# Adaptive-norm transformer block with windowed grouped-query attention and gated feed-forward

A Trainium2 kernel in Tile, and a series of changes to it. Each change is traced through the code, then its result is given.

The kernel runs one conditioned transformer block over 1024 tokens in two halves of 512: attention, gates, output projection and a gated feed-forward. Most weights arrive in `raw` tiles by DMA, ScalarE copies them to a high part, VectorE or GpSimd subtracts to get a low part, and TensorE multiplies the parts in three matmuls per slice. The feed-forward forms each of 22 row blocks from the seven block products of `STEPS`, where bank `a` collects steps 0, 2, 4 and 6, bank `b` step 1 and bank `c` steps 3 and 5. `prepare` works through the units of `order` part by part, two parts to a unit, `run_chain` issues the sums that build `T1` to `T4`, and `evict` takes results out of PSUM. Tile adds the semaphores from the tile accesses; inside `with tc.manual_schedule():` the engines keep the order of the code.

## The inputs

The reference program's inputs, by name, type and shape:

~~~text
x: float32 [1, 1024, 1024]
c: float32 [1, 1024]
w_ada: float32 [1, 1024, 6144]
b_ada: float32 [1, 6144]
norm1_g: float32 [1, 1024]
w_in: float32 [1, 1024, 3840]
gm_v_g: float32 [1, 512]
gm_w_s: float32 [1, 8, 128, 128]
gm_b_s: float32 [1, 8, 128]
q_norm_g: float32 [1, 64]
k_norm_g: float32 [1, 64]
attn_sink: float32 [1, 8]
w_a: float32 [1, 512, 1024]
w_b: float32 [1, 512, 1024]
w_o: float32 [1, 1024, 1024]
norm2_g: float32 [1, 1024]
w_ffn_in: float32 [1, 1024, 5632]
w_ffn_out: float32 [1, 2816, 1024]
~~~

## The kernel

This version passes the check below. Parts that the changes do not touch are left out, as marked.

~~~python
from contextlib import ExitStack
import concourse.bass as bass
import concourse.tile as tile
from concourse import mybir
from concourse.masks import make_identity
from concourse._compat import with_exitstack
F32 = mybir.dt.float32
F32R = mybir.dt.float32r
BF16 = mybir.dt.bfloat16
AF = mybir.ActivationFunctionType
ALU = mybir.AluOpType
AX = mybir.AxisListType
PSUM = bass.MemoryType.PSUM
P = 128
D = 1024
S = 1024
KT = D // P
HALF = 512
NT = HALF // P
NB = S // P
GW = 512
GROUPS = 8
HD = 64
NH = 8
NKV = 2
QPK = NH // NKV
DFF = 2816
NF = DFF // P
EPS = 1e-6
NEG = -1e30
UNIT = 1024
FA, FB, FC = 2, 1, 4
PLAIN_GATES = 2
# ... lines 34 to 56 left out
):
# ... lines 58 to 60 left out
        def __init__(self, eng):
            self.eng = eng
        def __getattr__(self, name):
            f = getattr(self.eng, name)
            def call(*args, **kw):
                ins = f(*args, **kw)
                if in_order[0]:
                    tc.keep_in_program_order(ins)
                return ins
            return call
    V, A, G, T = (Engine(e) for e in (nc.vector, nc.scalar, nc.gpsimd, nc.tensor))
    pool = lambda name, bufs=1, **kw: tc.tile_pool(name=name, bufs=bufs, **kw)
# ... lines 73 to 78 left out
    dram = ctx.enter_context(tc.tile_pool(name="dram", bufs=1, space=bass.MemoryType.DRAM))
    psum = ctx.enter_context(pool("psum", 4, space=PSUM))
    n_names = [0]
    def nm(s):
        n_names[0] += 1
        return f"{s}_{n_names[0]}"
    def mm_bank():
        return psum.tile([P, 512], F32, tag="mm", name=nm("mm"))
    def at_bank():
        return psum.tile([P, 512], F32, tag="at", name=nm("at"))
    def tmp(dt=F32):
        return t2.tile([P, 512], dt, tag="t2", name=nm("t2"))
    def stream(tag):
        return t2.tile([P, 512], F32, tag=tag, name=nm(tag), bufs=2)
    def midt(dt, shape):
        return mid.tile([P, 2048], dt, tag="mid", name=nm("mid")).rearrange(
            "p (a b) -> p a b", a=shape
        )
    def hid():
        return hpool.tile([P, 2048], F32R, tag="h", name=nm("h")).rearrange(
            "p (a b) -> p a b", a=4
        )
    def sm(n, name):
        return small.tile([P, n], F32, tag=name, name=nm(name))
    def load(dst, src):
        tc.keep_in_program_order(nc.sync.dma_start(dst, src))
    def store(dst, src):
        nc.gpsimd.dma_start(dst, src)
    def after(ins, prev):
        if prev is not None:
            tc.add_manual_dep(
                ins.ins, prev.ins.name,
                mybir.DependencyInfo(mybir.DependencyClass.NoSync, mybir.DependencyReason.DATA),
                reason="issue order")
        return ins
    def raw_unit(src):
        r = wpool.tile([P, UNIT], F32, tag="raw", name=nm("raw"))
        load(r, src)
        return r
    def unit(src, eng=None, raw=None):
        r = raw if raw is not None else raw_unit(src)
        h = wpool.tile([P, UNIT], F32R, tag="wh", name=nm("wh"))
        l = wpool.tile([P, UNIT], F32R, tag="wl", name=nm("wl"))
        A.copy(h, r)
        (eng or V).tensor_tensor(l, r, h.bitcast(F32), op=ALU.subtract)
        return h, l
    def mm3(out, a, b, first, last):
        T.matmul(out, a[0], b[0], start=first, stop=False)
        T.matmul(out, a[0], b[1], start=False, stop=False)
        T.matmul(out, a[1], b[0], start=False, stop=last)
    ident = const.tile([P, P], F32, tag="ident", name="ident")
    make_identity(nc, ident)
    identr = const.tile([P, P], F32R, tag="identr", name="identr")
    V.tensor_copy(identr, ident)
    ones = const.tile([P, P], F32, tag="ones", name="ones")
    V.memset(ones, 1.0)
    zeros = const.tile([P, P], F32R, tag="zeros", name="zeros")
    V.tensor_scalar(zeros, ones, 0.0, None, op0=ALU.mult)
    nhalf = const.tile([P, 16], F32, tag="nhalf", name="nhalf")
    V.memset(nhalf, -0.5)
    epsc = const.tile([P, 1], F32, tag="epsc", name="epsc")
    V.memset(epsc, EPS)
    cc = const.tile([P, 72], F32, tag="cc", name="cc")
    bada, g1c, g2c, bsT = cc[:, :48], cc[:, 48:56], cc[:, 56:64], cc[:, 64:72]
    base = const.tile([P, 48], F32, tag="base", name="base")
    def load_cond():
        crow = wpool.tile([P, UNIT], F32, tag="raw", name="crow")[0:1, :]
        load(crow, c.unsqueeze(0))
        load(cc, cols)
        return crow
    def silu_rows(crow):
        pcs = [at_bank() for _ in range(2)]
        for i, pc in enumerate(pcs):
            T.matmul(pc, ones[0:1, :], crow[:, i * 512 : (i + 1) * 512], start=True, stop=True)
        return pcs
    def silu_cond(pcs):
        for i, pc in enumerate(pcs):
            A.activation(silu_c[:, i * 512 : (i + 1) * 512], pc, AF.Silu)
    mod = const.tile([P, 48], F32, tag="mod", name="mod")
    acc_mod = const.tile([P, 48], F32, tag="acc_mod", name="acc_mod")
    SH1, SC1, GT1, SH2, SC2, GT2 = (8 * i for i in range(6))
    def ada_base():
        for sc, g in ((SC1, g1c), (SC2, g2c)):
            V.scalar_tensor_tensor(out=base[:, sc : sc + 8], in0=bada[:, sc : sc + 8], scalar=1.0,
                                   in1=g, op0=ALU.add, op1=ALU.mult)
        V.tensor_scalar(base[:, GT1:SH2], bada[:, GT1:SH2], 0.5, None, op0=ALU.mult)
    def ada_dot(r, col, cast=None):
        c1 = slice(col, col + 1)
        V.scalar_tensor_tensor(
# ... lines 168 to 187 left out
    x1d = dram.tile([D, S], F32, tag="x1d", name="x1d")
    hd = dram.tile([2, D, HALF], F32, tag="hd", name="hd")
    cd = dram.tile([P, D], F32, tag="cd", name="cd")
    pd = dram.tile([2, KT, 2, P, HALF], F32, tag="pd", name="pd")
    md = dram.tile([2, PLAIN_GATES * P, HALF], F32, tag="md", name="md")
    NP = NF // 2
    wS = dram.tile([NP, P, 4 * HALF], F32, tag="wS", name="wS")
    tA = dram.tile([NP, P, 4 * HALF], F32, tag="tA", name="tA")
    tB = dram.tile([NP, P, 4 * HALF], F32, tag="tB", name="tB")
# ... lines 197 to 199 left out
    silu_c = apool.tile([P, D], F32, tag="silu_c", name="silu_c")
    rows = apool.tile([P, GW + 2 * HD + NH], F32, tag="rows", name="rows")
    vgain, gq, gk = rows[:, :GW], rows[:, GW : GW + HD], rows[:, GW + HD : GW + 2 * HD]
    sinkb = rows[:, GW + 2 * HD :]
    gqk = apool.tile([P, HD], F32, tag="gqk", name="gqk")
    nsink = apool.tile([P, NH], F32, tag="nsink", name="nsink")
    bias = apool.tile([P, NH, 384], BF16, tag="bias", name="bias")
    def attention_constants():
        load(rows, rowv.partition_broadcast(P))
        tc.keep_in_program_order(V.scalar_tensor_tensor(
            out=gqk, in0=gq, scalar=HD ** -0.5, in1=gk, op0=ALU.mult, op1=ALU.mult))
        V.tensor_scalar(nsink, sinkb, -1.0, None, op0=ALU.mult)
# ... lines 212 to 219 left out
    def build_bias(d0, d1, heads):
        for h in heads:
            V.scalar_tensor_tensor(
                out=bias[:, h, :], in0=d0, scalar=-(2.0 ** -(h + 1)), in1=d1, op0=ALU.mult,
                op1=ALU.add,
            )
    kbuf = apool.tile([P, 2, NKV, 5 * P], F32R, tag="kbuf", name="kbuf")
    def open_bank(bank, one, zero):
        T.matmul(bank, zero, one.unsqueeze(1).to_broadcast([P, 4, P]), start=True, stop=False)
    def keep_going(bank, one, zero, n):
        for _ in range(n):
            T.matmul(bank, zero, one.unsqueeze(1).to_broadcast([P, 4, P]), start=False, stop=False)
    def rstd(sums, n, r):
        ms = sm(5, "ms")
        V.tensor_scalar(ms[:, :n], sums, 1.0 / D, EPS, op0=ALU.mult, op1=ALU.add)
        G.tensor_tensor(r[:, :n], ms[:, :n], nhalf[:, :n], op=ALU.pow)
    def col_rstd(ss, n, r):
        pt = at_bank()
        for i in range(n):
            T.matmul(pt[:, i : i + 1], ss[:, i * P : (i + 1) * P], ones[:, 0:1], start=True, stop=True)
        rstd(pt[:, :n], n, r)
    def spread(r, n):
        bc = at_bank()
        for i in range(n):
            T.matmul(bc[:, i * P : (i + 1) * P], r[:, i : i + 1].to_broadcast([P, P]), ident,
                     start=True, stop=True)
        return bc[:, : n * P]
    def ss_tile():
        return small.tile([P, 640], F32, tag="ss", name=nm("ss"), bufs=1)
    rcol = [const.tile([P, 5], F32, tag=f"rcol{i}", name=f"rcol{i}") for i in range(4)]
    def sumsq(src, first, ss):
        if first:
            A.activation(ss, src, AF.Square)
        else:
            q = tmp()
            A.activation(q, src, AF.Square)
            V.tensor_tensor(ss, ss, q, op=ALU.add)
    def modulate(src, rb, k, sc, sh, hH, hL, dst):
        shift = mod[:, sh + k : sh + k + 1]
        V.scalar_tensor_tensor(out=dst, in0=src, scalar=mod[:, sc + k : sc + k + 1], in1=rb,
                               op0=ALU.mult, op1=ALU.mult)
        A.activation(hH, dst, AF.Identity, bias=shift)
        V.scalar_tensor_tensor(out=hL, in0=dst, scalar=shift, in1=hH.bitcast(F32),
                               op0=ALU.add, op1=ALU.subtract)
    def split(src, dh, dl, eng=None):
        A.copy(dh, src)
        (eng or V).tensor_tensor(dl, src, dh.bitcast(F32), op=ALU.subtract)
    def kv_norms(banks, n):
        ms = sm(10, "kms")
        i = 0
# ... lines 270 to 282 left out
    def v_tile(ps):
        vt = attp.tile([P, 2, P], F32R, tag="vt", name=nm("vt"), bufs=5)
        for h in range(NKV):
            split(ps[:, h * HD : (h + 1) * HD], vt[:, h, h * HD : (h + 1) * HD],
                  vt[:, h, (1 - h) * HD : (2 - h) * HD])
        return vt
    def k_scale(ps, r, kd):
        for h in range(NKV):
            V.scalar_tensor_tensor(
                out=kd[:, h, 0, :], in0=ps[:, h * HD : (h + 1) * HD], scalar=r[:, h : h + 1],
                in1=gqk, op0=ALU.mult, op1=ALU.mult,
            )
        V.tensor_copy(kd[:, :, 1, :], kd[:, :, 0, :])
# ... lines 296 to 315 left out
    def q_mult(q, r):
        q3 = q.rearrange("p (h d) -> p h d", d=HD)
        V.tensor_tensor(q3, q3, r.unsqueeze(2).to_broadcast([P, NH, HD]), op=ALU.mult)
    def q_split(q):
        q3 = q.rearrange("p (h d) -> p h d", d=HD)
        out = []
        for g in range(2):
            qg = q3[:, g * 4 : g * 4 + 4, :]
            qhl = attp.tile([P, 512], F32R, tag="pt", name=nm("qhl"), bufs=6)
# ... lines 325 to 335 left out
    def window(b, koff):
        lo = max(b - 1, 0)
        hi = min(b + 1, NB - 1)
        return lo - koff, hi - lo + 1, (lo - b + 1) * P
    act = [None]
    def scores(b, koff, kv, qs):
# ... lines 342 to 346 left out
        for j in range(QPK):
# ... lines 348 to 351 left out
            lb = attp.tile([P, 384], F32, tag="lb", name=nm("lb"), bufs=8)[:, :n]
# ... lines 353 to 366 left out
    def normalise(lbs, es, den):
        V.tensor_tensor(den, den, es, op=ALU.add)
        V.reciprocal(den, den)
        for j in range(QPK):
            V.tensor_scalar(lbs[j], lbs[j], den[:, j : j + 1], None, op0=ALU.mult)
    def transposed(lbs):
        pts = []
        for c in range(0, lbs[0].shape[-1], P):
# ... lines 375 to 377 left out
            pH = attp.tile([P, 512], F32R, tag="pt", name=nm("pH"), bufs=6)
            pL = attp.tile([P, 512], F32R, tag="pt", name=nm("pL"), bufs=6)
# ... lines 380 to 397 left out
    EARLY = 6
# ... lines 399 to 401 left out
    def open_ffn():
        apool_ctx.close()
        fp = ffn_ctx.enter_context(pool("ffn"))
        fps.append(fp)
        for part in range(2):
            t = fp.tile([P, 2048], F32R, tag=f"b22{'hl'[part]}", name=nm("first"))
            firsts[part] = t
    def first_unit(i):
        r = raw_unit(w_gate[EARLY - 2 + i])
        h, l = (firsts[p][:, i * UNIT : (i + 1) * UNIT] for p in range(2))
        A.copy(h, r)
        V.tensor_tensor(l, r, h.bitcast(F32), op=ALU.subtract)
        return h, l
# ... lines 415 to 423 left out
    def ada_late(r, col, row):
        V.scalar_tensor_tensor(out=r, in0=r, scalar=1.0, in1=row, op0=ALU.mult, op1=ALU.mult,
                               accum_out=acc_mod[:, col : col + 1])
        if col % 4 == 3:
# ... lines 428 to 434 left out
            else:
                V.tensor_tensor(mod[:, b], acc_mod[:, b], bada[:, b], op=ALU.add)
    def ada_next(n, row=None):
        for _ in range(n):
            col = ada_queue.pop(0)
            ada_late(raw_unit(w_ada2[col - GT1]), col, silu_c if row is None else row)
    def ada_load():
        r = midt(F32, 2)
        for i in range(2):
            col = ada_queue.pop(0)
            load(r[:, i, :], w_ada2[col - GT1])
            ada_loaded.append((r[:, i, :], col))
    def x_rows(hf, k):
        return xT[k * P : (k + 1) * P, hf * HALF : (hf + 1) * HALF]
    def half(hf):
        base = hf * NT
        koff = 0 if hf == 0 else NT - 1
        if hf == 0:
# ... lines 453 to 485 left out
            wq, wk = ([wpool.tile([P, UNIT], F32R, tag=x, name=nm(x)) for x in ("wh", "wl")]
# ... lines 487 to 507 left out
        for k in range(KT):
            if hf == 0:
# ... lines 510 to 537 left out
                if src is not None:
                    raw = raw_unit(src)
                    w_next = [wpool.tile([P, UNIT], F32R, tag=x, name=nm(x)) for x in ("wh", "wl")]
# ... lines 541 to 618 left out
        for b in range(3):
            w = 512 if hf == 0 and b < 2 else 256
            r = attp.tile([P, 512], F32, tag="pt", name=nm("kraw"), bufs=6)
# ... lines 622 to 636 left out
        due = [0]
        def prepare(eng=G):
            if srcs:
                units.append(unit(srcs.pop(0), eng))
        def begin_unit():
            r = raw_unit(srcs.pop(0))
            h, l = (wpool.tile([P, UNIT], F32R, tag=x, name=nm(x)) for x in ("wh", "wl"))
            A.copy(h, r)
            units.append((h, l))
            return lambda: V.tensor_tensor(l, r, h.bitcast(F32), op=ALU.subtract)
        def prepare_due():
            for _ in range(due[0]):
                prepare()
            due[0] = 0
        def gate_part(wg, pg, ks):
            for k in ks:
                kc = slice(k * P, (k + 1) * P)
                mm3(pg, (wg[0][:, kc], wg[1][:, kc]),
                    (hH[k // 4][:, k % 4, :], hL[k // 4][:, k % 4, :]), k == 0, k == KT - 1)
        def gate(wg):
            pg = mm_bank()
            gate_part(wg, pg, range(KT))
            return pg
        def u_filler(k, ts):
# ... lines 661 to 671 left out
            if k % 2 and ts[-1] == NT - 1:
                due[0] += 1
        def gate_filler(i, ks):
            if ks[0] == 0:
                gates0.append(mm_bank())
            gate_part(units[4 + i], gates0[i], ks)
            if ks[-1] == KT - 1 and i < 2:
                due[0] += 1
        fillers = [(u_filler, k, (t, t + 1)) for k in range(KT) for t in (0, 2)]
        fillers += [(gate_filler, i, (k, k + 1)) for i in range(4) for k in range(0, KT, 2)]
        def fill(n):
            for _ in range(n):
                if fillers:
                    f = fillers.pop(0)
                    f[0](*f[1:])
# ... lines 687 to 698 left out
        kdt = mid.tile([P, 2048], F32, tag="mid", name=nm("kd")).rearrange(
# ... lines 700 to 719 left out
        def q_step(s):
            i, kv = work[s]
            return scores(base + i, koff, kv, qs[i // 2][:, (i % 2) * 8 : (i % 2) * 8 + 8, :])
# ... lines 723 to 809 left out
        def gate_act(pg):
            sg = tmp()
            A.activation(sg, pg, AF.Tanh, scale=0.5)
            return sg
# ... lines 814 to 900 left out
    Q = HALF
    def fpt(name):
        return fps[0].tile([P, 2048], F32R, tag=name, name=nm(name)).rearrange("p (a b) -> p a b", a=4)
    def split_low(src, h, l):
        V.tensor_tensor(l, src, h.bitcast(F32), op=ALU.subtract)
    def split2(src, h, l):
        A.copy(h, src)
        split_low(src, h, l)
    def pool_dma(dst, src):
        nc.gpsimd.dma_start(dst, src)
    def dma(dst, src):
        nc.sync.dma_start(dst, src)
    def wtiles(n=UNIT):
        h = wpool.tile([P, UNIT], F32R, tag="wh", name=nm("wh"))
        l = wpool.tile([P, UNIT], F32R, tag="wl", name=nm("wl"))
        return h[:, :n], l[:, :n]
    gblk = {}
    tokens, tokens_late, tokens_raw = [], [], []
    def tokens_begin():
# ... lines 920 to 923 left out
        gblk.update(T1=(t1h, t1l), T2=(t2h, t2l), B22=(b22h, b22l))
        def low(name, src, k):
            h, l = gblk[name]
            V.tensor_tensor(l[:, k, :], src[:, k, :], h[:, k, :].bitcast(F32), op=ALU.subtract)
        def t1_sum(k):
            V.tensor_tensor(x0[:, k, :], m0[:, k, :], x0[:, k, :], op=ALU.subtract)
            A.copy(t1h[:, k, :], x0[:, k, :])
        def t2_sum(k):
            V.scalar_tensor_tensor(out=x0[:, k, :], in0=x1[:, k, :], scalar=shift(k + 4),
                                   in1=x0[:, k, :], op0=ALU.add, op1=ALU.add)
            A.copy(t2h[:, k, :], x0[:, k, :])
            A.activation(b22h[:, k, :], x1[:, k, :], AF.Identity, bias=shift(k + 4))
        def t34_sum(q, k):
            m = (m0, m1)[q]
            V.scalar_tensor_tensor(out=m[:, k, :], in0=x0[:, k, :], scalar=shift(k + 4 * q),
                                   in1=m[:, k, :], op0=ALU.subtract, op1=ALU.subtract)
        def t34_split(name, m, k):
            if k == 0:
                gblk[name] = (midt(F32R, 4), midt(F32R, 4))
            A.copy(gblk[name][0][:, k, :], m[:, k, :])
        def b22_low(k):
            V.scalar_tensor_tensor(out=b22l[:, k, :], in0=x1[:, k, :], scalar=shift(k + 4),
                                   in1=b22h[:, k, :].bitcast(F32), op0=ALU.add, op1=ALU.subtract)
# ... lines 947 to 963 left out
    def run_tokens(n):
        for _ in range(n):
            if tokens:
                tokens.pop(0)()
    GD = range(PLAIN_GATES, KT)
    ga_raw, gb_raw, gunits = {}, {}, {}
    gsum = []
    def load_ga(d):
        if d < KT:
            ga_raw[d] = raw_unit(w_ga[d])
    def load_gb(d):
        if d < KT:
            gb_raw[d] = raw_unit(w_gb[d])
    def gate_sums(d, u):
        if d < KT:
            if not gsum:
                gsum.append(fps[0].tile([P, UNIT], F32, tag="ru", name="gsum"))
# ... lines 981 to 989 left out
    def gate_source(d, u):
        return (ga_raw[d], gsum[0], gsum[0], gb_raw[d][:, Q:])[u] if u else ga_raw[d]
    def gate_high(d, u):
        if d < KT:
            gunits[d, u] = wtiles(UNIT if u < 3 else Q)
            A.copy(gunits[d, u][0], gate_source(d, u))
    def gate_low(d, u):
        if d < KT:
            split_low(gate_source(d, u), *gunits[d, u])
            if u == 3:
                load_ga(d + 2)
    STEPS = ((0, 0, "B11", "a", True), (0, 1, "B21", "b", True), (1, 0, "T2", "a", False),
             (1, 1, "T1", "c", True), (2, 1, "T3", "a", False), (2, 0, "B22", "c", False),
             (3, 0, "T4", "a", False))
    def multiply(w, part, t, o, first):
        for k in range(4):
            ks = slice(part * Q + k * P, part * Q + (k + 1) * P)
            h, l = w[0][:, ks], w[1][:, ks]
            x, y = t[0][:, k, :], t[1][:, k, :]
            for j, (p, q) in enumerate(((h, x), (h, y), (l, x))):
                T.matmul(o, p, q, start=first and k + j == 0, stop=k == 3 and j == 2,
                         skip_group_check=True)
    def gate_products(hH, hL):
        gblk["B11"], gblk["B21"] = ((hH[q], hL[q]) for q in range(2))
        merged, m_split = [], []
        in_order[0] = True
        def load_p(d):
            out = {}
            if d < KT:
                for hf in (0, 1):
                    for g in (0, 1):
                        t = out[hf, g] = stream("xs" if hf else "hs")
                        load(t, pd[hf, d, g])
            return out
        def merge(s, p):
            V.scalar_tensor_tensor(out=s, in0=s, scalar=1.0, in1=p, op0=ALU.add, op1=ALU.mult)
# ... lines 1026 to 1029 left out
        for d in GD:
            banks = {}
            for i, (u, part, t, b, first) in enumerate(STEPS):
                if first:
                    banks[b] = mm_bank() if b == "a" else at_bank()
                multiply(gunits[d, u], part, gblk[t], banks[b], first)
                bank = banks[b]
                copies = i in (0, 2, 3)
                if i == 0:
                    s = tmp()
                    A.copy(s, bank)
                elif i == 2:
                    v = tmp()
                    A.copy(v, bank)
                elif i == 3:
                    c22 = tmp()
                    A.copy(c22, bank)
                if i == 0:
# ... lines 1048 to 1069 left out
                if d == KT - 1:
                    if i == 2:
                        mH, mL = [hid(), hid()], [hid(), hid()]
                    if 2 <= i < 6:
                        for k in range(2 * i - 4, min(2 * i - 2, KT - 1)):
                            split(merged[0][k // 4][:, k % 4, :], mH[k // 4][:, k % 4, :],
                                  mL[k // 4][:, k % 4, :])
# ... lines 1077 to 1080 left out
                if (d, i) == (GD[0], 5):
                    for hf in range(2):
                        merged.append([midt(F32, 4), midt(F32, 4)])
                        pool_dma(merged[hf][0][:, :PLAIN_GATES, :],
                                 md[hf].rearrange("(a p) t -> p a t", p=P))
# ... lines 1086 to 1095 left out
                elif i == 6:
                    c21 = tmp()
                    A.activation(c21, bank, AF.Tanh, scale=-0.5)
                    merge(c21, ps[1, 1])
# ... lines 1100 to 1104 left out
    def out_projection(hf, m, m_next):
        mH, mL = m
        if hf == 1:
            h2[0] = [[hid(), hid()], [hid(), hid()]]
            dst = h2[0]
            x1B.extend([midt(F32, 4), midt(F32, 4)])
            h2m.extend([midt(F32, 4), midt(F32, 4)])
        else:
            out = [[midt(F32R, 4), midt(F32R, 4)] for _ in range(2)]
            cond = midt(F32, 2)[:, 0, :]
            load(cond, cd)
        ss = ss_tile()[:, :HALF]
        def second_norm(k):
            xk = stream("hs")
            load(xk, x1d[k * P : (k + 1) * P, :HALF])
            hi, lo = (t[k // 4][:, k % 4, :] for t in dst)
            modulate(xk, rb, k, SC2, SH2, hi, lo, h2m[k // 4][:, k % 4, :])
        for d in range(KT):
            wo = wo_units.pop(0)
            if d + 2 < KT:
                wo_units.append(unit(w_o[d + 2]))
            elif hf == 0:
                wo_units.append(unit(w_o[d + 2 - KT]))
            elif d == KT - 1:
                raw1 = raw_unit(w_gate[1])
                raw2.append(raw_unit(w_gate[2]))
            if hf == 1 and d == 6:
                early.append(unit(w_gate[0], V))
            in_order[0] = hf == 0 and d < 2 or hf == 1 and d > 5
            if hf == 1 and d in (2, 5):
                early.append(first_unit(d // 3))
            xr = stream("xs")
            load(xr, x_rows(hf, d))
            pw = mm_bank()
            for k in range(KT):
                kc = slice(k * P, (k + 1) * P)
                mm3(pw, (wo[0][:, kc], wo[1][:, kc]),
                    (mH[k // 4][:, k % 4, :], mL[k // 4][:, k % 4, :]), k == 0, k == KT - 1)
            if hf == 1:
                if d == 0:
# ... lines 1145 to 1149 left out
            else:
                ada_next((0, 0, 2, 2, 2, 2, 0, 0)[d], cond)
                split(m_next[d // 4][:, d % 4, :], out[0][d // 4][:, d % 4, :],
                      out[1][d // 4][:, d % 4, :])
            x1 = tmp() if hf == 0 else x1B[d // 4][:, d % 4, :]
            V.scalar_tensor_tensor(out=x1, in0=pw, scalar=mod[:, GT1 + d : GT1 + d + 1], in1=xr,
                                   op0=ALU.mult, op1=ALU.add)
            sumsq(x1, d == 0, ss)
            store(x1d[d * P : (d + 1) * P, hf * HALF : (hf + 1) * HALF], x1)
            if hf == 1 and d == KT - 1:
                early.append(unit(None, V, raw1))
        in_order[0] = False
        sums.append(ss)
        if hf == 0:
            return out
    half(0)
    m = gate_products(*half(1))
    m = out_projection(0, *m)
    out_projection(1, m, None)
    fp = fps[0]
    B11, B21 = ((h2[0][0][q], h2[0][1][q]) for q in range(2))
    T1, T2 = ((fpt(f"{n}h"), fpt(f"{n}l")) for n in ("tt1", "tt2"))
    RG, RU, U = {}, {}, {}
    a22 = []
    def gate_raw(f):
        r = wpool.tile([P, UNIT], F32, tag="raw", name=nm("raw"))
        dma(r, w_gate[f])
        return r
    def load_gate(f):
        if f < NF:
            RG[f] = gate_raw(f)
        else:
            fetch(f - NF)
    def load_up(f):
        if f < NF:
            RU[f] = ups[f % 2]
            dma(RU[f], w_up[f])
    def prep(f, u, part):
        g, r = RG[f], RU.get(f)
        if part == 0:
            if u == 1:
                V.tensor_tensor(ws[:, Q:], r[:, :Q], r[:, Q:], op=ALU.add)
                V.scalar_tensor_tensor(out=ws[:, :Q], in0=ws[:, Q:], scalar=-1.0, in1=g[:, :Q],
                                       op0=ALU.mult, op1=ALU.subtract)
            elif u == 2:
                V.tensor_tensor(ws[:, Q:], g[:, :Q], r[:, :Q], op=ALU.add)
                V.tensor_tensor(ws[:, :Q], g[:, Q:], ws[:, :Q], op=ALU.subtract)
            U[f, u] = wtiles(UNIT if u < 3 else Q)
            A.copy(U[f, u][0], (g, ws, ws, a22[0] if f == 0 else r[:, Q:])[u])
            return
        h, l = U[f, u]
        V.tensor_tensor(l, (g, ws, ws, a22[0] if f == 0 else r[:, Q:])[u], h.bitcast(F32), op=ALU.subtract)
        if u == 2:
            load_gate(f + 3)
        if u == 3 and f or (f, u) == (0, 2):
            load_up(f + 2)
    BLK = {"B11": B11, "B21": B21, "T1": T1, "T2": T2}
    banks, keep, hidden = {}, {}, {}
    def product(f, i):
        u, part, t, b, first = STEPS[i]
        t = BLK[t]
        if first:
            banks[f, b] = mm_bank() if b == "a" and f % 6 > 1 else at_bank()
        multiply(U[f, u], part, t, banks[f, b], first)
    def hidden_tiles(f):
        e, t = divmod(f, 2)
        if e not in hidden:
            hidden[e] = [mid.tile([P, 2048], F32, tag="mid", name=nm("hid"))]
        o = hidden[e][0]
        return [o[:, i * Q : (i + 1) * Q] for i in (2 * t, 2 * t + 1)]
    def evict(f, i):
        a, b, c = (banks.get((f, x)) for x in "abc")
        e, t = divmod(f, 2)
        if i == 0:
            keep[f, "s"] = stream("hs") if f in (4, 5) else tmp()
            A.copy(keep[f, "s"], a)
        elif i == 1:
            s = keep[f, "s"]
            V.tensor_tensor(s, b, s, op=ALU.add)
            A.activation(s, s, AF.Silu)
        elif i == 2:
            keep[f, "v"] = hidden_tiles(f)[0] if f == 1 else stream("xs")
            A.copy(keep[f, "v"], a)
        elif i == 3:
            keep[f, "c"] = hidden_tiles(f)[1] if f == 1 else stream("xs")
            A.copy(keep[f, "c"], c)
        elif i == 4:
            V.tensor_tensor(keep[f, "c"], a, keep[f, "c"], op=ALU.add)
        elif i == 5:
            v = keep[f, "v"]
            V.tensor_tensor(v, c, v, op=ALU.add)
            A.activation(v, v, AF.Silu)
        else:
            o = hidden_tiles(f)
            for t, x, y in ((o[1], keep[f, "c"], keep[f, "v"]), (o[0], a, keep[f, "s"])):
                V.scalar_tensor_tensor(out=t, in0=x, scalar=-1.0, in1=y, op0=ALU.mult, op1=ALU.mult)
    later = []
    def run_later(n):
        for _ in range(n):
            if later:
                later.pop(0)()
    def hidden_sums(f):
        e, t = divmod(f, 2)
        if t == 0:
            hidden[e].append(mid.tile([P, 2048], F32, tag="mid", name=nm("hid")))
        o, n = hidden[e]
        b = [o[:, i * Q : (i + 1) * Q] for i in range(4)]
        d = [n[:, i * Q : (i + 1) * Q] for i in range(4)]
        if t == 0:
            later.append(lambda: V.tensor_tensor(d[0], b[0], b[1], op=ALU.subtract))
            return
        pool_dma(tA[e], o)
        later.append(lambda: V.scalar_tensor_tensor(out=d[1], in0=d[0], scalar=-1.0, in1=b[3],
                                                    op0=ALU.mult, op1=ALU.subtract))
        later.append(lambda: V.tensor_tensor(d[2], b[3], b[1], op=ALU.subtract))
        later.append(lambda: (V.scalar_tensor_tensor(out=d[3], in0=d[1], scalar=-1.0, in1=b[2],
                                                     op0=ALU.mult, op1=ALU.subtract),
                              pool_dma(tB[e], n)))
    wo_raw = {}
    def load_out(e):
        wo_raw[e] = mid.tile([P, 2048], F32, tag="mid", name=nm("wo"))
        for t in range(2):
            pool_dma(wo_raw[e][:, t * UNIT : (t + 1) * UNIT], w_out[2 * e + t])
    def out_sums(e, part):
        w = wo_raw[e]
        a11, a21, a12, a22 = (w[:, i * Q : (i + 1) * Q] for i in range(4))
        out, a, b = ((a22, a21, a22), (a21, a11, a21), (a11, a22, a11), (a12, a11, a12))[part]
        V.tensor_tensor(out, a, b, op=ALU.add)
        if part == 3:
            pool_dma(wS[e], w)
    X0, X1 = x1B
    SHA = lambda k: mod[:, SH2 + k : SH2 + k + 1]
    chain = []
    def scaled(x, k, col, rb):
        V.scalar_tensor_tensor(out=x[:, k, :], in0=x[:, k, :], scalar=mod[:, SC2 + col : SC2 + col + 1],
                               in1=rb, op0=ALU.mult, op1=ALU.mult)
    def low(src, t, k):
        V.tensor_tensor(t[1][:, k, :], src, t[0][:, k, :].bitcast(F32), op=ALU.subtract)
    def t1_sum(k):
        V.tensor_tensor(X0[:, k, :], h2m[0][:, k, :], X0[:, k, :], op=ALU.subtract)
        A.copy(T1[0][:, k, :], X0[:, k, :])
    def t2_sum(k):
        V.scalar_tensor_tensor(out=X0[:, k, :], in0=X1[:, k, :], scalar=SHA(k + 4),
                               in1=X0[:, k, :], op0=ALU.add, op1=ALU.add)
        A.copy(T2[0][:, k, :], X0[:, k, :])
    def t34_sum(q, k):
        m = h2m[q][:, k, :]
        V.scalar_tensor_tensor(out=m, in0=X0[:, k, :], scalar=SHA(k + 4 * q), in1=m,
                               op0=ALU.subtract, op1=ALU.subtract)
        A.copy(BLK[("T3", "T4")[q]][0][:, k, :], m)
    def b22_low(k):
        t = BLK["B22"]
        V.scalar_tensor_tensor(out=t[1][:, k, :], in0=X1[:, k, :], scalar=SHA(k + 4),
                               in1=t[0][:, k, :].bitcast(F32), op0=ALU.add, op1=ALU.subtract)
    def b22_high(k):
        A.activation(BLK["B22"][0][:, k, :], X1[:, k, :], AF.Identity, bias=SHA(k + 4))
    def chain_12(rb):
        for k in range(4):
            chain.append(lambda k=k: scaled(X0, k, k, rb))
            chain.append(lambda k=k: t1_sum(k))
            chain.append(lambda k=k: scaled(X1, k, k + 4, rb))
            if k:
                chain.append(lambda k=k: low(X0[:, k - 1, :], T2, k - 1))
            chain.append(lambda k=k: low(X0[:, k, :], T1, k))
            chain.append(lambda k=k: t2_sum(k))
        chain.append(lambda: low(X0[:, 3, :], T2, 3))
    def chain_rest():
        def new_block(name):
            BLK[name] = (midt(F32R, 4), midt(F32R, 4))
        BLK["B22"] = (fpt("b22h"), fpt("b22l"))
        for name, q in (("T3", 0), ("T4", 1)):
            for k in range(4):
                chain.append(lambda k=k, q=q, name=name: (k or new_block(name), t34_sum(q, k)))
                if k:
                    chain.append(lambda k=k, q=q, name=name:
                                 low(h2m[q][:, k - 1, :], BLK[name], k - 1))
            chain.append(lambda q=q, name=name: low(h2m[q][:, 3, :], BLK[name], 3))
    def run_chain(n):
        for _ in range(n):
            if chain:
                chain.pop(0)()
    AHEAD = {(2, 0): 1, (3, 0): 1, (3, 1): 1, (4, 0): 1, (4, 1): 1}
    FIRST = {(0, 3): (4, (), 0), (1, 3): (4, (0, 1), 0), (0, 2): (0, (2, 3), 0), (1, 2): (2, (), 1),
             (0, 4): (2, (), 1), (0, 5): (2, (), 0), (1, 4): (2, (), 2), (1, 5): (0, (), 2),
             (0, 6): (0, (), 2), (1, 6): (0, (), 2)}
    order = [(0, 1), (0, 2), (1, 1), (1, 2), (0, 3), (1, 3)]
    order += [(f, u) for f in range(2, NF) for u in range(1 if f < EARLY else 0, 4)]
    steps = list(FIRST) + [(f, i) for f in range(2, NF) for i in range(2 if f < EARLY else 0, 7)]
    place = {fu: n for n, fu in enumerate(order)}
    parts = [(fu, p) for fu in order for p in range(2)]
    done = [0]
    def prepare(to, n=99):
        while n and done[0] < min(len(parts), 2 * to + 2):
            (f, u), p = parts[done[0]]
            prep(f, u, p)
            done[0] += 1
            n -= 1
    def out_row(e, t, d):
        return w_out[2 * e + t][:, d * Q : (d + 1) * Q]
    def blk(x, i):
        return lambda e: x[e][:, i * Q : (i + 1) * Q]
    OUT = (
# ... lines 1352 to 1362 left out
    def fetch(n):
        if n < len(work):
            i, e = work[n]
            if outp:
                r = outp[0].tile([P, UNIT], F32, tag="raw2", name=nm("raw2"))
            else:
                r = wpool.tile([P, UNIT], F32, tag="raw", name=nm("raw"))
            raws[n] = r
            dma(r[:, :Q], OUT[i][0](e))
            dma(r[:, Q:], OUT[i][1](e))
    def split_step(n):
        if n < len(work):
            if n % 5 < 3:
                ready[n] = wtiles()
            else:
                ready[n] = [outp[0].tile([P, UNIT], F32R, tag=f"o{x}", name=nm(f"o{x}"), bufs=2)
                            for x in "hl"]
            split2(raws[n], *ready[n])
    with tc.manual_schedule():
        U[4, 0], U[5, 0], U[0, 0], U[1, 0] = early
        buf = mid.tile([P, 2048], F32, tag="mid", name=nm("ws"))
        ws, ups = buf[:, :UNIT], (buf[:, UNIT:], fp.tile([P, UNIT], F32, tag="ru", name="ru"))
        g3 = gate_raw(3)
        load_gate(0)
        load_up(0)
        load_up(1)
        product(0, 0)
        U[2, 0] = wtiles()
        split2(raw2[0], *U[2, 0])
        evict(0, 0)
        load_gate(1)
        product(0, 1)
        col_rstd(sums[1], NT, rcol[3])
        evict(0, 1)
        U[3, 0] = wtiles()
        split2(g3, *U[3, 0])
        load_gate(2)
        product(1, 0)
        rb = spread(rcol[3], NT)
        evict(1, 0)
        a22.append(ss_tile()[:, :Q])
        dma(a22[0], w_up[0][:, Q:])
        prepare(0, 1)
        chain_12(rb)
        for f in range(1, EARLY):
            for i in range(2):
                if (f, i) == (1, 0):
                    continue
                product(f, i)
                run_chain(2)
                evict(f, i)
                run_chain(1)
                prepare(2, AHEAD.get((f, i), 0))
        run_chain(99)
        chain_rest()
        for f, i in steps:
            product(f, i)
            u = place[f, STEPS[i][0]]
            if (f, i) == (NF - 1, 4):
                split_step(0)
            copies = f > 1 and i in (0, 2, 3)
            if copies:
                evict(f, i)
            if f < 2:
                ops, rows, n = FIRST[f, i]
                copies = i == 2
                if copies:
                    evict(f, i)
                prepare(99, min(n, 1))
                run_chain(ops)
                for k in rows:
                    b22_high(k)
                for k in range(4) if (f, i) == (0, 2) else ():
                    b22_low(k)
                prepare(99, max(n - 1, 0))
            else:
                prepare(u + 2, 1)
            if not copies:
                evict(f, i)
            if 1 < f < EARLY or f > 1 and i == 6:
                prepare(u + 2, 1)
            if i == 6:
                hidden_sums(f)
            elif f > 2:
                run_later(1)
            if f >= EARLY:
                e, p = divmod(7 * (f - EARLY) + i, 10)
                if e < NP and p == 0:
                    load_out(e)
                if e < NP and p == 5:
                    later.extend(lambda e=e, p=p: out_sums(e, p) for p in range(4))
            if (f, i) == (NF - 1, 5):
                split_step(1)
        ffn_ctx.close()
# ... lines 1457 to 1460 left out
        for n in range(2, 4):
            split_step(n)
        acc = [[None, None], [None, None]]
        c1, e7, e4 = (midt(F32, 4) for _ in range(3))
        def load_acc(q, hf):
            acc[q][hf] = midt(F32, 4)
            pool_dma(acc[q][hf], x1d[q * HALF : (q + 1) * HALF, hf * HALF : (hf + 1) * HALF]
                .rearrange("(a p) t -> p a t", p=P))
        def put(q, hf, d, cs=slice(0, Q)):
            (dma if (q, hf) == (0, 1) else pool_dma)(
                outT[(4 * q + d) * P : (4 * q + d + 1) * P, hf * HALF + cs.start : hf * HALF + cs.stop],
                acc[q][hf][:, d, cs])
        def finish(i, d, bank, cs=slice(0, Q)):
            gt = mod[:, GT2 + d : GT2 + d + 1]
            if i == 0:
# ... lines 1476 to 1484 left out
            elif i == 4:
                V.tensor_tensor(e4[:, d, :], e4[:, d, :], bank, op=ALU.subtract)
            elif i == 5:
                last5[d] = tmp()
                A.copy(last5[d], bank)
            else:
# ... lines 1491 to 1502 left out
        def second_row(d):
            for hf, x in enumerate((e4, e7)):
                o = acc[1][hf][:, d, :]
                V.scalar_tensor_tensor(out=o, in0=x[:, d, :], scalar=ngt[:, d : d + 1], in1=o,
                                       op0=ALU.mult, op1=ALU.add)
                put(1, hf, d)
        ngt = sm(4, "ngt")
        cond = midt(F32, 2)[:, 0, :]
        gt2 = []
        def step_mm(n, d, cs=slice(0, Q)):
            i, e = work[n]
            _, _, b, first = OUT[i]
            w = ready[n]
            ds, ts = slice(d * P, (d + 1) * P), slice(Q + cs.start, Q + cs.stop)
            for j, (p, q) in enumerate(((0, 0), (0, 1), (1, 0))):
                T.matmul(sets[b][d][:, cs], w[p][:, ds], w[q][:, ts], start=first and e + j == 0,
                         stop=e == NP - 1 and j == 2, skip_group_check=True)
        sets = {}
        for n, (i, e) in enumerate(work):
            _, _, b, first = OUT[i]
            if e == 0 and first:
                sets[b] = [at_bank() if b else mm_bank() for _ in range(4)]
            last = n == len(work) - 1
            if n < len(work) - 2:
                for d in range(4):
                    step_mm(n, d)
            elif last:
                halves = (slice(0, 256), slice(256, 512))
                for d in range(4):
                    for cs in halves if d == 3 else (slice(0, Q),):
                        for m in (n - 1, n):
                            step_mm(m, d, cs)
# ... lines 1535 to 1537 left out
            if n == 6:
                dma(cond, cd)
            if 8 <= n < 24 and n % 2 == 0:
                r = wpool.tile([P, UNIT], F32, tag="raw", name=nm("raw"))
                dma(r, w_ada2[GT2 - GT1 + n // 2 - 4])
                gt2.append(r)
            if n > 11 and n % 2 == 0 and gt2:
                ada_late(gt2.pop(0), GT2 + n // 2 - 6, cond)
                if n == 26:
                    V.tensor_scalar(ngt, mod[:, GT2 + 4 : GT2 + 8], -1.0, None, op0=ALU.mult)
            if n in (8, 24, 40, 52):
                m = (8, 24, 40, 52).index(n)
# ... lines 1550 to 1563 left out
    def ft(w):
        k, n = w.shape
        return w.reshape(k // 128, 128, n // 128, 128).transpose(2, 1, 0, 3).reshape(n // 128, 128, k)
    def tm(w, kk):
        k, n = w.shape
        return w.reshape(k // 128 // kk, kk, 128, n).transpose(0, 2, 1, 3).reshape(-1, 128, kk * n)
    def col(v):
        return v.reshape(-1, 128).T
# ... lines 1572 to 1601 left out
def kernel(**inputs):
# ... lines 1603 to 1609 left out
    for name, a in _layout(inputs).items():
        arrays[f"in_{name}_dram"] = a
        args.append(nc.dram_tensor(f"in_{name}_dram", a.shape, _mybir.dt.from_np(a.dtype), kind="ExternalInput").ap())
    args.append(nc.dram_tensor("out_0_dram", (1024, 1024), _mybir.dt.float32, kind="ExternalOutput").ap())
# ... lines 1614 to 1619 left out
~~~

## The check

Each version is built for the chip and then run in the instruction-level simulator with its race detector on. The run must end, and the outputs must be finite and agree with the reference within bounds. A version can fail by a data race (a PSUM bank conflict among them), a semaphore race, a deadlock, NaN or inf, wrong values, a read of memory that it has not written, or a refusal by the build. The simulator fills memory that was never written with NaN and refuses most reads of bytes that still belong to an earlier tile. Tile gives a tile its slot at its first write; tiles of one tag take their slots in the order in which the code first writes them, while other ready work may be reordered; a deadlock over slots is found when the kernel is built.

## Change 1, to the kernel above

~~~diff
--- before.py
+++ after.py
@@ -1409,9 +1409,8 @@
                 if (f, i) == (1, 0):
                     continue
                 product(f, i)
-                run_chain(2)
+                run_chain(3)
                 evict(f, i)
-                run_chain(1)
                 prepare(2, AHEAD.get((f, i), 0))
         run_chain(99)
         chain_rest()
@@ -1436,11 +1435,9 @@
                     b22_low(k)
                 prepare(99, max(n - 1, 0))
             else:
-                prepare(u + 2, 1)
+                prepare(u + 2, 2 if i == 6 or f < EARLY else 1)
             if not copies:
                 evict(f, i)
-            if 1 < f < EARLY or f > 1 and i == 6:
-                prepare(u + 2, 1)
             if i == 6:
                 hidden_sums(f)
             elif f > 2:
~~~

The change issues three `chain_12` operations before each `evict` of the opening rows instead of two before and one after, and folds the second `prepare(u + 2, 1)` into one call ahead of the uncopied `evict`. Two things are to be checked: whether every operation now ahead of an `evict` waits on nothing which that `evict` frees, and whether `prepare` claims `wh` and `wl` slots only after their last products are issued.

`chain_12` appends 5 operations for `k` 0, 6 for each of `k` 1 to 3 and one at the end, 24 in all. The loop has nine pairs `(f, i)`; the first eight still issue three each, and the ninth finds none left. They write `X0`, `X1`, `T1` and `T2` and read `h2m[0]`, `mod` and the bank `rb`, which `spread` claimed before. `evict(f, 0)` only copies bank `a`, which lives on to step 6; `evict(f, 1)` gives back bank `b`. The four `at` slots hold `a` of rows 0 and 1, `rb` and one `b`, and no chain operation claims a bank. Each waits only on `rb`, on earlier chain operations and on work issued before the loop.

For `f` of 2 and up, `2 if i == 6 or f < EARLY else 1` equals the former two calls added up, and the limit `2 * to + 2` with `to` at `u + 2` is unchanged. Units are consumed in the order of `place`, so at most `u`, `u + 1` and `u + 2` still have products to come. The slot claimed belongs to a unit below `u`, whose products precede `product(f, i)` and do not need the `evict` that follows it.

Verdict: it passes the check.

Result: the version passed the check.

## Change 2, to the kernel above

~~~diff
--- before.py
+++ after.py
@@ -1195,13 +1195,13 @@
                 V.tensor_tensor(ws[:, Q:], g[:, :Q], r[:, :Q], op=ALU.add)
                 V.tensor_tensor(ws[:, :Q], g[:, Q:], ws[:, :Q], op=ALU.subtract)
             U[f, u] = wtiles(UNIT if u < 3 else Q)
-            A.copy(U[f, u][0], (g, ws, ws, a22[0] if f == 0 else r[:, Q:])[u])
+            A.copy(U[f, u][0], (g, ws, ws, r[:, Q:])[u])
             return
         h, l = U[f, u]
-        V.tensor_tensor(l, (g, ws, ws, a22[0] if f == 0 else r[:, Q:])[u], h.bitcast(F32), op=ALU.subtract)
+        V.tensor_tensor(l, (g, ws, ws, r[:, Q:])[u], h.bitcast(F32), op=ALU.subtract)
         if u == 2:
             load_gate(f + 3)
-        if u == 3 and f or (f, u) == (0, 2):
+        if u == 3:
             load_up(f + 2)
     BLK = {"B11": B11, "B21": B21, "T1": T1, "T2": T2}
     banks, keep, hidden = {}, {}, {}
~~~

The change makes `prep(0, 3)` read its operand from `RU[0]` rather than from `a22[0]`, and issues `load_up(2)` after unit (0, 3) instead of after unit (0, 2). Two things are to be checked: whether `RU[0]` holds the first up row unchanged until both parts of `prep(0, 3)` have read it, and whether `RU[2]` is loaded before `prep(2, 1)` reads it.

`load_up(0)` fills `ups[0]`, which is `buf[:, UNIT:]`; `ws` is the other half, `buf[:, :UNIT]`. `load_up` writes `ups[f % 2]`, so `load_up(1)` goes to `ups[1]` and `load_up(2)` is the first to return to `ups[0]`. Unit (0, 3) is fifth in `order`, parts 8 and 9, both made in step (1, 4). Part 8 copies `r[:, Q:]`, part 9 subtracts from it, and only then does `if u == 3:` issue `load_up(2)`. Both reads stand before the overwriting DMA on the same tile, so Tile makes the DMA wait. The columns are those of `w_up[0][:, Q:]`, the same numbers that `a22[0]` received.

Step (1, 5) makes parts 10 and 11, and step (0, 6) makes part 12, the first of (2, 1). `RU[2]` was bound and its DMA issued at part 9, so the VectorE read of part 12 waits for that DMA. `load_up(2)` itself waits on part 9, whose `wl` slot comes from units whose products are issued: U[1, 1] was finished by (1, 3) and (1, 2). The still loaded `a22` tile has no reader left.

Verdict: it passes the check.

Result: the version passed the check.

## Change 3, on top of change 2

~~~diff
--- before.py
+++ after.py
@@ -1170,7 +1170,6 @@
     B11, B21 = ((h2[0][0][q], h2[0][1][q]) for q in range(2))
     T1, T2 = ((fpt(f"{n}h"), fpt(f"{n}l")) for n in ("tt1", "tt2"))
     RG, RU, U = {}, {}, {}
-    a22 = []
     def gate_raw(f):
         r = wpool.tile([P, UNIT], F32, tag="raw", name=nm("raw"))
         dma(r, w_gate[f])
@@ -1329,7 +1328,7 @@
             if chain:
                 chain.pop(0)()
     AHEAD = {(2, 0): 1, (3, 0): 1, (3, 1): 1, (4, 0): 1, (4, 1): 1}
-    FIRST = {(0, 3): (4, (), 0), (1, 3): (4, (0, 1), 0), (0, 2): (0, (2, 3), 0), (1, 2): (2, (), 1),
+    FIRST = {(0, 3): (4, (), 0), (1, 3): (4, (), 0), (0, 2): (0, range(4), 0), (1, 2): (2, (), 1),
              (0, 4): (2, (), 1), (0, 5): (2, (), 0), (1, 4): (2, (), 2), (1, 5): (0, (), 2),
              (0, 6): (0, (), 2), (1, 6): (0, (), 2)}
     order = [(0, 1), (0, 2), (1, 1), (1, 2), (0, 3), (1, 3)]
@@ -1400,8 +1399,6 @@
         product(1, 0)
         rb = spread(rcol[3], NT)
         evict(1, 0)
-        a22.append(ss_tile()[:, :Q])
-        dma(a22[0], w_up[0][:, Q:])
         prepare(0, 1)
         chain_12(rb)
         for f in range(1, EARLY):
@@ -1409,9 +1406,8 @@
                 if (f, i) == (1, 0):
                     continue
                 product(f, i)
-                run_chain(2)
+                run_chain(3)
                 evict(f, i)
-                run_chain(1)
                 prepare(2, AHEAD.get((f, i), 0))
         run_chain(99)
         chain_rest()
~~~

The change drops the `a22` tile and its load, runs all four `b22_high` calls at step (0, 2), and issues three chain operations before each early `evict`. Two things are to be checked: whether every slice of `BLK["B22"]` is written before `b22_low` and `product(0, 5)` read it, and whether the chain operations ahead of `evict(f, 1)` need nothing that this `evict` releases.

`chain_rest` binds `BLK["B22"]` before `steps` begins, and `run_chain(99)` has by then left `X1` scaled in all four slices. At step (0, 2) `rows` is `range(4)`: ScalarE writes high slices 0 to 3, then `b22_low` reads each one and writes the low slice. `product(0, 5)`, the first reader of `B22`, comes three steps later. The tags `b22h` and `b22l` were held by `firsts`, which is U[4, 0] and U[5, 0]; their last reader, `product(5, 1)`, is issued in the opening loop. With `prep` reading `r[:, Q:]`, no reader of the `a22` list is left, and the `a22` in `out_sums` is a local name.

The nine opening pairs issue 27 operations' worth of calls for 24 in `chain_12`. `evict(f, 1)` adds bank `b` into `keep[f, "s"]` and releases that bank. The four `at` slots hold `a` of rows 0 and 1, `rb` and this `b`; the next claimant is a later product, issued after the `evict`. The chain operations use `X0`, `X1`, `h2m[0]`, `T1`, `T2`, `mod` and the already written `rb`, and claim no bank.

Verdict: it passes the check.

Result: the version passed the check.

## Change 4, to the kernel above

~~~diff
--- before.py
+++ after.py
@@ -1131,8 +1131,8 @@
             if hf == 1 and d == 6:
                 early.append(unit(w_gate[0], V))
             in_order[0] = hf == 0 and d < 2 or hf == 1 and d > 5
-            if hf == 1 and d in (2, 5):
-                early.append(first_unit(d // 3))
+            if hf == 1 and d in (0, 1):
+                early.append(first_unit(d))
             xr = stream("xs")
             load(xr, x_rows(hf, d))
             pw = mm_bank()
~~~

The change calls `first_unit` at `d` 0 and 1 of the second `out_projection` instead of at `d` 2 and 5. Two things are to be checked: whether the slots behind `firsts` are free of their earlier `b22h` and `b22l` tiles when `first_unit` writes them, and whether the `raw` loads, kept in program order, can all obtain slots beside those of the `w_o` units.

`firsts` carries the tags `b22h` and `b22l`, which the `B22` pair of `gblk` used before. That pair is last read by `multiply` at step 5 of `gate_products`, and the calls `gate_products(*half(1))` and `out_projection(0, *m)` both stand before `out_projection(1, m, None)`. For its slots the write at `d` 0 therefore waits only on work already issued. The next tile of these tags is written by `b22_high`, after `product(5, 1)`. `early` still receives units 4, 5, 0 and 1 in that order, as its unpacking expects.

Apart from the rows that `second_norm` loads, the kept load order begins `w_o[2]`, `w_gate[4]`, `x` row 0, `w_o[3]`, `w_gate[5]`, `x` row 1. A `raw` tile is free after one ScalarE copy and one VectorE subtraction. For the two gate rows these write `firsts` and claim no `wh`. For `w_o[d + 2]` the slot comes from the unit that the preceding `d` multiplied, 24 matmuls already issued, whose banks drain with `xr` rows loaded earlier in the same order. Every wait points backward, so the loads obtain their slots in turn.

Verdict: it passes the check.

Result: the version passed the check.

## Change 5, on top of change 1

~~~diff
--- before.py
+++ after.py
@@ -1433,7 +1433,7 @@
                     b22_high(k)
                 for k in range(4) if (f, i) == (0, 2) else ():
                     b22_low(k)
-                prepare(99, max(n - 1, 0))
+                prepare(99, n - 1)
             else:
                 prepare(u + 2, 2 if i == 6 or f < EARLY else 1)
             if not copies:
~~~

The change passes `n - 1` instead of `max(n - 1, 0)` to the second `prepare` call in the steps of rows 0 and 1. Two things are to be checked: whether the loop in `prepare` stops at the intended part for every count in `FIRST`, and whether each `wtiles` pair written there finds `wh` and `wl` slots whose products are already issued.

`while n and done[0] < min(len(parts), 2 * to + 2)` ends on `n` only when `n` is exactly 0. Counts 1 and 2 of `FIRST` give 0 and 1. Count 0 gives -1, which is true and falls further, so only the bound is left. `order` has 6 + 12 + 64 = 82 units, and the bound is 164 parts.

Step (0, 3) comes first with count 0. Six parts are done, so U[0, 1], U[0, 2] and U[1, 1] hold `wh` slots. The call now writes a `wtiles` pair for each of the 79 other units. `wpool` has three `wh` slots, and the products of these 79 units are still to come, so some ScalarE copy into `wh` finds no slot.

TensorE can still issue (1, 3), (0, 2) and (1, 2), which gives back U[0, 1] and U[1, 1]. `product(0, 4)` adds into bank `a` after `evict(0, 2)` has copied it, and that `A.copy(keep[f, "v"], a)` stands behind the blocked copy on ScalarE. U[0, 2] and every unit just prepared stay held, and the circle is closed.

Verdict: it deadlocks.

Result: the version deadlocked.

~~~text
DeadlockException: Deadlock detected!
Tile wh_1152_6029 (needed by I-6031, InstTensorCopy from kernel.py::66) is waiting for a slot of tag 'wh' of pool 'wpool' (bufs=3); all of that tag's slots are held by wh_1130_5889, wh_1147_6019, wh_1150_6025.
If the tiles on a line above must be live at the same time, raise bufs= for their tag or give some of them another tag.
  line 1611, in kernel: with _tile.TileContext(nc) as tc:
~~~

## Change 6, on top of change 3

~~~diff
--- before.py
+++ after.py
@@ -1131,8 +1131,8 @@
             if hf == 1 and d == 6:
                 early.append(unit(w_gate[0], V))
             in_order[0] = hf == 0 and d < 2 or hf == 1 and d > 5
-            if hf == 1 and d in (2, 5):
-                early.append(first_unit(d // 3))
+            if hf == 1 and d in (0, 1):
+                early.append(first_unit(d))
             xr = stream("xs")
             load(xr, x_rows(hf, d))
             pw = mm_bank()
@@ -1210,12 +1210,23 @@
         if first:
             banks[f, b] = mm_bank() if b == "a" and f % 6 > 1 else at_bank()
         multiply(U[f, u], part, t, banks[f, b], first)
+    def plain_row(f):
+        o = banks[f, "x"] = at_bank()
+        w = U[f, 3]
+        for part, t in enumerate((B11, B21)):
+            for k in range(4):
+                ks = slice(part * Q + k * P, part * Q + (k + 1) * P)
+                for j, (p, q) in enumerate(((0, 0), (0, 1), (1, 0))):
+                    T.matmul(o, w[p][:, ks], t[q][:, k, :], start=part + k + j == 0,
+                             stop=part == 1 and k == 3 and j == 2)
     def hidden_tiles(f):
         e, t = divmod(f, 2)
         if e not in hidden:
             hidden[e] = [mid.tile([P, 2048], F32, tag="mid", name=nm("hid"))]
         o = hidden[e][0]
         return [o[:, i * Q : (i + 1) * Q] for i in (2 * t, 2 * t + 1)]
+    def evict_plain(f):
+        V.tensor_tensor(hidden_tiles(f)[0], banks[f, "x"], keep[f, "s"], op=ALU.mult)
     def evict(f, i):
         a, b, c = (banks.get((f, x)) for x in "abc")
         e, t = divmod(f, 2)
@@ -1227,10 +1238,10 @@
             V.tensor_tensor(s, b, s, op=ALU.add)
             A.activation(s, s, AF.Silu)
         elif i == 2:
-            keep[f, "v"] = hidden_tiles(f)[0] if f == 1 else stream("xs")
+            keep[f, "v"] = tmp() if f == 1 else stream("xs")
             A.copy(keep[f, "v"], a)
         elif i == 3:
-            keep[f, "c"] = hidden_tiles(f)[1] if f == 1 else stream("xs")
+            keep[f, "c"] = stream("xs")
             A.copy(keep[f, "c"], c)
         elif i == 4:
             V.tensor_tensor(keep[f, "c"], a, keep[f, "c"], op=ALU.add)
@@ -1314,26 +1325,30 @@
         chain.append(lambda: low(X0[:, 3, :], T2, 3))
     def chain_rest():
         def new_block(name):
-            BLK[name] = (midt(F32R, 4), midt(F32R, 4))
-        BLK["B22"] = (fpt("b22h"), fpt("b22l"))
-        for name, q in (("T3", 0), ("T4", 1)):
+            if name == "B22":
+                BLK[name] = (fpt("b22h"), fpt("b22l"))
+                for k in range(4):
+                    b22_high(k)
+            else:
+                BLK[name] = (midt(F32R, 4), midt(F32R, 4))
+        for name, q in (("T3", 0), ("B22", None), ("T4", 1)):
             for k in range(4):
+                if q is None:
+                    chain.append(lambda k=k: (k or new_block("B22"), b22_low(k)))
+                    continue
                 chain.append(lambda k=k, q=q, name=name: (k or new_block(name), t34_sum(q, k)))
                 if k:
                     chain.append(lambda k=k, q=q, name=name:
                                  low(h2m[q][:, k - 1, :], BLK[name], k - 1))
-            chain.append(lambda q=q, name=name: low(h2m[q][:, 3, :], BLK[name], 3))
+            if q is not None:
+                chain.append(lambda q=q, name=name: low(h2m[q][:, 3, :], BLK[name], 3))
     def run_chain(n):
         for _ in range(n):
             if chain:
                 chain.pop(0)()
-    AHEAD = {(2, 0): 1, (3, 0): 1, (3, 1): 1, (4, 0): 1, (4, 1): 1}
-    FIRST = {(0, 3): (4, (), 0), (1, 3): (4, (), 0), (0, 2): (0, range(4), 0), (1, 2): (2, (), 1),
-             (0, 4): (2, (), 1), (0, 5): (2, (), 0), (1, 4): (2, (), 2), (1, 5): (0, (), 2),
-             (0, 6): (0, (), 2), (1, 6): (0, (), 2)}
-    order = [(0, 1), (0, 2), (1, 1), (1, 2), (0, 3), (1, 3)]
-    order += [(f, u) for f in range(2, NF) for u in range(1 if f < EARLY else 0, 4)]
-    steps = list(FIRST) + [(f, i) for f in range(2, NF) for i in range(2 if f < EARLY else 0, 7)]
+    PLAIN = ((0, 3),)
+    order = [(f, u) for f in range(NF) for u in range(1 if f < EARLY else 0, 4) if (f, u) not in PLAIN]
+    steps = [(f, i) for f in range(NF) for i in range(2 if f < EARLY else 0, 7 if f else 6)]
     place = {fu: n for n, fu in enumerate(order)}
     parts = [(fu, p) for fu in order for p in range(2)]
     done = [0]
@@ -1406,38 +1421,44 @@
                 if (f, i) == (1, 0):
                     continue
                 product(f, i)
+                if (f, i) == (3, 1):
+                    U[0, 3] = wtiles()
+                    A.copy(U[0, 3][0], RU[0])
                 run_chain(3)
                 evict(f, i)
-                prepare(2, AHEAD.get((f, i), 0))
+                if i and f == 2:
+                    prepare(0)
+                if i and f > 3:
+                    prepare(1, 1)
+                if (f, i) == (3, 1):
+                    split_low(RU[0], *U[0, 3])
         run_chain(99)
+        prepare(1)
+        load_up(2)
+        plain_row(0)
         chain_rest()
+        run_chain(4)
+        evict_plain(0)
         for f, i in steps:
             product(f, i)
+            if chain:
+                run_chain(2 if (f, i) < (0, 5) else 0)
             u = place[f, STEPS[i][0]]
             if (f, i) == (NF - 1, 4):
                 split_step(0)
-            copies = f > 1 and i in (0, 2, 3)
+            copies = f and i in (0, 2, 3) or f < 2 and i in (4, 5)
             if copies:
                 evict(f, i)
-            if f < 2:
-                ops, rows, n = FIRST[f, i]
-                copies = i == 2
-                if copies:
-                    evict(f, i)
-                prepare(99, min(n, 1))
-                run_chain(ops)
-                for k in rows:
-                    b22_high(k)
-                for k in range(4) if (f, i) == (0, 2) else ():
-                    b22_low(k)
-                prepare(99, max(n - 1, 0))
-            else:
+            prepare(u + 2, 1)
+            if chain:
+                run_chain(2 if (f, i) != (0, 5) else 0)
+            if i == 6 or f < EARLY:
                 prepare(u + 2, 1)
             if not copies:
                 evict(f, i)
-            if 1 < f < EARLY or f > 1 and i == 6:
-                prepare(u + 2, 1)
-            if i == 6:
+            if (f, i) == (0, 5):
+                evict(0, 6)
+            if i == 6 or (f, i) == (0, 5):
                 hidden_sums(f)
             elif f > 2:
                 run_later(1)
~~~

The change computes row 0's up product directly with `plain_row`, skips its step 6, reorders the opening steps and the `B22` split, and calls `first_unit` at `d` 0 and 1. Two things are to be checked: whether `first_unit` finds its `raw` and `b22h`/`b22l` slots free, and whether `hidden_tiles(0)[0]` holds `evict_plain`'s product when `hidden_sums(0)` and `tA` use it.

`firsts` reuses the tags of the `B22` pair in `gblk`, last read in `gate_products`, which is called before both output projections. The `raw` tiles for `w_gate[4]` and `w_gate[5]` are copied and subtracted into `firsts`, claim no `wh`, and queue behind `w_o` units whose slots come from matmuls already issued. The first place holds.

`evict_plain(0)` writes `hidden_tiles(0)[0]` from the bank `x` and `keep[0, "s"]` before the step loop. Row 0's steps are 2 to 5, and at (0, 5) the code calls `evict(0, 6)`. Its `else` branch still runs the pair loop, whose second entry is `(o[0], a, keep[f, "s"])`. So VectorE writes `o[0]` again with the negated product of `a` and `keep[0, "s"]`.

Bank `a` of row 0 has taken steps 0, 2 and 4 only; step 6, which adds `T4`, is not in `steps`. The sum is incomplete and replaces the plain product. `hidden_sums(0)` then forms `d[0]` from it, row 1's `hidden_sums` stores it through `pool_dma(tA[e], o)`, and the output multiplies wrong hidden values.

Verdict: it gives wrong values.

Result: the version gave wrong values.

~~~text
output 0 (1, 1024, 1024): relative error 1.395e-01 (under 2e-2 is asked for); farthest at (0, 330, 694): 63.736534118652344 for 15.295991897583008
~~~
